# A change to a kernel

A Trainium2 kernel in Tile for eight cores. Each change is traced through the code before it is run; then its result is given, and at the end why.

## The inputs

From the reference program:

~~~python
D_MODEL = 2048
BATCH = 1
SEQ = 256
DEPTH = 2
CONV_DIM = D_MODEL // 2
CONV_GROUPS = 8
CONV_GROUP_DIM = CONV_DIM // CONV_GROUPS
CONV_WIDTH = 31
CONV_PAD = (CONV_WIDTH - 1) // 2
SGU_DIM = D_MODEL // 2
SGU_HEADS = 8
SGU_HEAD_DIM = SGU_DIM // SGU_HEADS
CHUNK = 128
IN_DIM = 2 * CONV_DIM + 2 * SGU_DIM
MIX_DIM = CONV_DIM + SGU_DIM
FNET_GROUPS = 8
FNET_GROUP_DIM = D_MODEL // FNET_GROUPS
D_FF = ((8 * D_MODEL + 3 * 256 - 1) // (3 * 256)) * 256
N_EVEN = (DEPTH + 1) // 2
N_ODD = DEPTH // 2
RMS_EPS = 1e-6
LN_EPS = 1e-5
kernel_name = "hybrid_conv_sgu_fnet_encoder"
_first_inputs = setup_float32
_narrow_inputs = setup_float32
~~~

The reference program's inputs, by name, type and shape, before any split over the cores:

~~~text
x: bfloat16 [1, 256, 2048]
mix_norm_g: bfloat16 [2, 2048]
ffn_norm_g: bfloat16 [2, 2048]
final_norm_g: bfloat16 [2048]
ab_w_in: bfloat16 [1, 2048, 4096]
conv_dw_w: bfloat16 [1, 31, 1024]
conv_dw_b: bfloat16 [1, 1024]
conv_ln_g: bfloat16 [1, 1024]
conv_ln_b: bfloat16 [1, 1024]
sgu_ln_g: bfloat16 [1, 1024]
sgu_ln_b: bfloat16 [1, 1024]
sgu_w: bfloat16 [1, 8, 128, 128]
sgu_b: bfloat16 [1, 8, 128]
ab_w_out: bfloat16 [1, 2048, 2048]
fnet_w_out: bfloat16 [1, 2048, 2048]
fnet_b_out: bfloat16 [1, 2048]
ffn_w_gate: bfloat16 [2, 2048, 5632]
ffn_w_up: bfloat16 [2, 2048, 5632]
ffn_w_down: bfloat16 [2, 5632, 2048]
~~~

## The kernel

This version passes the check below.

~~~python
import ml_dtypes
import numpy as np
import concourse.bass as bass
from concourse import mybir
AF = mybir.ActivationFunctionType
OP = mybir.AluOpType
AX = mybir.AxisListType
BF = mybir.dt.bfloat16
F32 = mybir.dt.float32
PSUM = bass.MemoryType.PSUM
G8 = [list(range(8))]
RMS_EPS = 1e-6
LN_EPS = 1e-5
D = 2048
FS = 704
def input_shard_spec():
    m = ("core_a", "core_b", "hbm")
    return {
        "x": (None, None, m),
        "mix_norm_g": (None, m),
        "ffn_norm_g": (None, m),
        "final_norm_g": (m,),
        "ab_w_in": (None, m, None),
        "conv_dw_w": (None, None, m),
        "conv_dw_b": (None, m),
        "conv_ln_g": (None, m),
        "conv_ln_b": (None, m),
        "sgu_ln_g": (None, m),
        "sgu_ln_b": (None, m),
        "sgu_w": (None, m, None, None),
        "sgu_b": (None, m, None),
        "ab_w_out": (None, None, m),
        "fnet_w_out": (None, None, m),
        "fnet_b_out": (None, m),
        "ffn_w_gate": (None, None, m),
        "ffn_w_up": (None, None, m),
        "ffn_w_down": (None, m, None),
    }
def _tables():
    ident = np.eye(128)
    center = 0.5 * (np.eye(128) - 1.0 / 128)
    n = np.arange(256)
    ang = 2 * np.pi * np.outer(n, n) / 256
    c, s = np.cos(ang) / 16, np.sin(ang) / 16
    dft = np.concatenate([c, s, -s], axis=1).reshape(2, 128, 768).transpose(1, 0, 2)
    return (
        np.concatenate([ident, center], axis=1).astype(ml_dtypes.bfloat16),
        np.ascontiguousarray(dft).astype(ml_dtypes.bfloat16),
    )
def kernel(tc, ins, outs):
    nc = tc.nc
    ins = {k: v[tuple(slice(None) for _ in v.shape)] for k, v in ins.items()}
    PE, ACT, DVE, POOL, SP = nc.tensor, nc.scalar, nc.vector, nc.gpsimd, nc.sync
    out = outs[0][0]
    x = ins["x"][0]
    t_id, t_dft = _tables()
    d_id = nc.inline_tensor(t_id, "tab_id")
    d_dft = nc.inline_tensor(t_dft, "tab_dft")
    import contextlib
    with contextlib.ExitStack() as es:
        def pool(name, **kw):
            return es.enter_context(tc.tile_pool(name=name, bufs=1, **kw))
        cst = pool("cst")
        wts = pool("wts")
        act = pool("act")
        rcv = pool("rcv")
        tmp = es.enter_context(tc.tile_pool(name="tmp", bufs=2))
        pm = es.enter_context(tc.tile_pool(name="pm", bufs=6, space=PSUM))
        pq = es.enter_context(tc.tile_pool(name="pq", bufs=2, space=PSUM))
        def mmps(name="mm"):
            return pm.tile([128, 512], F32, name=name, tag="mm")
        def smps(name="sm"):
            return pq.tile([128, 512], F32, name=name, tag="sm")
        es.enter_context(tc.manual_schedule())
        dep_info = mybir.DependencyInfo(mybir.DependencyClass.Sync, mybir.DependencyReason.DATA)
        gate = [None]
        def load(o, i):
            d = SP.dma_start(out=o, in_=i)
            if gate[0] is not None:
                tc.add_manual_dep(d.ins, gate[0].ins.name, dep_info, reason="exchange first")
            return d
        idt = cst.tile([128, 256], BF, name="idt")
        rowg = cst.tile([2, 128], BF, name="rowg")
        rowa = cst.tile([31, 128], BF, name="rowa")
        rowb = cst.tile([6, 128], BF, name="rowb")
        rowc = cst.tile([4, 128], BF, name="rowc")
        row1 = cst.tile([1, 768], BF, name="row1")
        sw = cst.tile([128, 128], BF, name="sw")
        xo = act.tile([128, 2, 256], BF, name="xo")
        win = [wts.tile([128, 2, 1024], BF, name=f"wi{g}", tag=f"wi{g}") for g in range(4)]
        rows = lambda ap: ap.rearrange("a (n p) -> (a n) p", p=128)
        load(xo[:], x.rearrange("(h p) f -> p h f", p=128))
        ACT.dma_start(out=idt[:], in_=d_id[:])
        POOL.dma_start(out=rowg[:], in_=rows(ins["mix_norm_g"][0:1]))
        POOL.dma_start(out=rowa[:], in_=ins["conv_dw_w"][0])
        wsrc = ins["ab_w_in"][0].rearrange("(n p) f -> p n f", p=128)
        for g, n in ((1, 512), (0, 1024), (3, 1024)):
            for c in range(0, 1024, n):
                load(win[g][:, :, c:c + n], wsrc[:, :, g * 1024 + c:g * 1024 + c + n])
        ident, center = idt[:, 0:128], idt[:, 128:256]
        def load_small():
            load(win[2][:], wsrc[:, :, 2048:3072])
            load(sw[:], ins["sgu_w"][0, 0])
            for i, key in enumerate(("conv_dw_b", "conv_ln_g", "conv_ln_b", "sgu_ln_g")):
                load(rowc[i:i + 1], ins[key])
            load(row1[:, 0:128], ins["sgu_b"][0])
            load(row1[:, 128:256], ins["sgu_ln_b"])
            load(rowb[0:2], rows(ins["mix_norm_g"][1:2]))
            load(rowb[2:6], rows(ins["ffn_norm_g"]))
        def load_sq(w, key, qs=range(4)):
            s = ins[key][0].rearrange("(n p) f -> p n f", p=128)
            for q in qs:
                load(w[:, q * 4:q * 4 + 4, :], s[:, q * 4:q * 4 + 4, :])
        wo = wts.tile([128, 16, 256], BF, name="wo")
        gus, wds = {}, {}
        for l in range(2):
            gus[l] = (wts.tile([128, 16, 2, 384], BF, name=f"gua{l}", tag="gua"),
                      wts.tile([128, 16, 704], BF, name=f"gub{l}", tag="gub"))
            wds[l] = ([wts.tile([128, D], BF, name=f"wd{l}_{k}", tag=f"wi{k}" if l == 1 and k < 4 else f"wd{l}_{k}") for k in range(5)],
                      wts.tile([128, D // 2], BF, name=f"wdt{l}"))
        def load_gu(l, part, js=(0, 1), qs=range(4)):
            lo, hi = ((0, 384), (384, 704))[part]
            for j in js:
                s = ins[("ffn_w_gate", "ffn_w_up")[j]][l].rearrange("(n p) f -> p n f", p=128)
                for q in qs:
                    k = slice(q * 4, q * 4 + 4)
                    load(gus[l][part][:, k, 384 * j:384 * j + 320] if part else gus[l][part][:, k, j, :], s[:, k, lo:hi])
        def load_d(l, ks, tail=True):
            s = ins["ffn_w_down"][l]
            for k in ks:
                load(wds[l][0][k][:], s[k * 128:(k + 1) * 128, :])
            if tail:
                load(wds[l][1][0:64, :], s[640:704, 0:1024])
                load(wds[l][1][64:128, :], s[640:704, 1024:2048])
        dft = cst.tile([128, 2, 768], BF, name="dft")
        wf = wts.tile([128, 16, 256], BF, name="wf")
        R = {}
        for name, shape, dt in (
            ("ya", [128, 2096], BF), ("yb", [128, 2096], BF), ("sst", [128, 8, 4], F32), ("st", [128, 8, 2], F32),
            ("x1a", [128, 2, 8, 128], BF), ("x1b", [128, 8, 256], BF), ("f0a", [128, 8, 1], F32), ("f0b", [128, 8, 1], F32),
            ("p0a", [128, 8, 256], BF), ("p0b", [128, 2, 8, 128], BF), ("m1a", [128, 8, 1], F32), ("m1b", [128, 8, 1], F32),
            ("f1a", [128, 8, 1], F32), ("f1b", [128, 8, 1], F32),
            ("oc", [48, 8, 131], F32),
        ):
            R[name] = rcv.tile(shape, dt, name="r_" + name)
        bufs = [t[:] for t in R.values()]
        for a, b, n in (("ya", "oa", 128), ("yb", "ob", 80)):
            R[b] = R[a][0:n, :].bitcast(F32).rearrange("p (r f) -> p r f", r=8)
            R[a] = R[a][:, 0:2048].rearrange("p (m r f) -> p m r f", m=2, r=8)
        flat = lambda k: R[k][:].rearrange("p m r f -> p (m r f)").rearrange("p (r f) -> p r f", r=8)
        names = [k for k in R if k not in ("ya", "yb", "x1a", "p0b")]
        for k, v in {"z0": "x1b", "z3": "p0a", "x3b": "x1b", "p1a": "p0a"}.items():
            R[k] = R[v][:]
            names.append(k)
        for k, v in {"z1": "x1a", "z2": "p0b", "fyb": "yb"}.items():
            R[k] = flat(v)
            names.append(k)
        for k, v, n in (("p1b", "p0b", 160), ("p1c", "x1a", 96)):
            R[k] = flat(v)[:, :, 0:n]
            names.append(k)
        for k, v in {"ya": "ya", "yb": "yb", "x1a": "x1a", "p0b": "p0b", "fya": "ya", "x3a": "x1a"}.items():
            for m in range(2):
                R[f"{k}{m}"] = R[v][:, m]
                names.append(f"{k}{m}")
        order = ("st z1 z0 z3 z2 sst ya1 ya0 yb1 yb0 x1a0 x1a1 x1b f0a f0b p0a p0b0 m1a p0b1 m1b "
                 "fya0 fya1 fyb x3a0 x3a1 x3b f1a f1b p1a p1b oa ob p1c oc").split()
        assert sorted(order) == sorted(names)
        cc = es.enter_context(tc.collective(replica_groups=G8, shared_outs=bufs, sems=10))
        sem = {k: cc.sems[i % 10] for i, k in enumerate(order)}
        def part(name, m, r):
            return R[f"{name}{m}"][:, r, :] if f"{name}{m}" in R else R[name][:, r, m * 128:(m + 1) * 128]
        def xchg(name, src, kind="repeat"):
            pat = "R p f -> S p R f" if kind == "repeat" else "R p S f -> S p R f"
            dst = R[name][:, :, :]
            inc = cc.remote_dma_broadcast_einops(dst, src, remote_sem=sem[name], **{kind: pat})
            cc.wait_inc(sem[name], inc, acquire=[dst])
        HN = ("a", "b")
        GN = ("a", "b", "c")
        ones = cst.tile([128, 128], F32, name="ones")
        onesb = cst.tile([128, 512], BF, name="onesb")
        nhalf = cst.tile([128, 4], F32, name="nhalf")
        ypad = act.tile([128, 286], BF, name="ypad")
        tlz = cst.tile([128, 2, 2, 128], BF, name="tlz")
        DVE.memset(onesb[:], 1.0)
        DVE.memset(ones[:], 1.0)
        DVE.memset(nhalf[:], -0.5)
        DVE.memset(ypad[:], 0.0)
        DVE.memset(tlz[:], 0.0)
        dum = cst.tile([1, 8], F32, name="dum")
        ACT.activation(dum[:], ones[0:1, 0:8], AF.Gelu)
        def rsqrt(o, v):
            POOL.tensor_tensor(out=o, in0=v, in1=nhalf[0:v.shape[0], 0:v.shape[-1]], op=OP.pow)
        def fill(n):
            ps = mmps("fl")
            for _ in range(n):
                PE.matmul(ps[:], lhsT=onesb[:, 0:128], rhs=onesb[:], start=True, stop=True)
        fill(4)
        psg0 = smps()
        PE.matmul(psg0[:, 0:2], lhsT=rowg[:], rhs=ident[0:2, 0:2], start=True, stop=True)
        cola = cst.tile([128, 2], F32, name="cola")
        colt = cst.tile([128, 31], BF, name="colt")
        coltf = cst.tile([128, 31], F32, name="coltf")
        DVE.tensor_copy(cola[:], psg0[:, 0:2])
        cm = act.tile([128, 31, 128], BF, name="cm")
        def build_cm(lo, hi):
            n = hi - lo
            DVE.tensor_tensor(out=cm[:, lo:hi, :], in0=center.unsqueeze(1).broadcast_to([128, n, 128]),
                              in1=colt[:, lo:hi].unsqueeze(2).broadcast_to([128, n, 128]), op=OP.mult)
        def act_cm(lo, hi):
            for k in range(lo, hi):
                ACT.activation(cm[:, k, :], center, AF.Copy, scale=coltf[:, k:k + 1])
        xT = act.tile([128, 2, 256], BF, name="xT")
        st0 = act.tile([128, 2], F32, name="st0")
        rs0 = act.tile([128, 2], F32, name="rs0")
        v0 = act.tile([128, 2], F32, name="v0")
        for h in range(2):
            jk = tmp.tile([128, 256], BF, name="jk", tag="jkb")
            ACT.activation(jk[:], xo[:, h, :], AF.Square, accum_out=st0[:, h:h + 1], scale=float(D) ** -0.5)
        for k in range(2):
            ps = mmps()
            for h in range(2):
                PE.matmul(ps[:, h * 128:(h + 1) * 128], lhsT=xo[:, h, k * 128:(k + 1) * 128],
                          rhs=ident, start=True, stop=True)
            if k == 0:
                DVE.tensor_scalar(xT[:, 0, :], ps[:, 0:256], cola[:, 0:1], None, OP.mult)
            else:
                ACT.activation(xT[:, 1, :], ps[:, 0:256], AF.Copy, scale=cola[:, 1:2])
        DVE.tensor_scalar(st0[:], st0[:], RMS_EPS / 8, None, OP.add)
        xchg("st", st0[:])
        zm = [p.tile([128, 8, 2, 128], BF, name=f"zm{g}", tag=t)
              for g, (p, t) in enumerate(((act, "pm0"), (act, "pm1"), (wts, "wd0_3"), (wts, "wd0_4")))]
        def z_part(g):
            last = None
            for i in range(4):
                ps = mmps()
                if g == 3:
                    h, c = i // 2, i % 2
                    for k in range(2):
                        PE.matmul(ps[:], lhsT=xT[:, k, h * 128:(h + 1) * 128], rhs=win[g][:, k, c * 512:(c + 1) * 512],
                                  start=(k == 0), stop=(k == 1))
                    o, src = zm[g][:, c * 4:c * 4 + 4, h, :], ps[:].rearrange("p (s f) -> p s f", s=4)
                else:
                    for s in range(2):
                        for k in range(2):
                            PE.matmul(ps[:, s * 256:(s + 1) * 256], lhsT=win[g][:, k, (i * 2 + s) * 128:(i * 2 + s + 1) * 128],
                                      rhs=xT[:, k, :], start=(k == 0), stop=(k == 1))
                    o, src = zm[g][:, i * 2:i * 2 + 2, :, :], ps[:].rearrange("p (s h f) -> p s h f", s=2, h=2)
                if i == 1:
                    DVE.tensor_copy(o, src)
                else:
                    last = ACT.copy(out=o, in_=src)
            xchg(f"z{g}", zm[g][:].rearrange("p s h f -> p s (h f)"), kind="rearrange")
            return last
        def z_sum(g):
            ps = mmps()
            for r in range(8):
                PE.matmul(ps[:, 0:256], lhsT=ident, rhs=R[f"z{g}"][:, r, :], start=(r == 0), stop=(r == 7))
            return ps
        gate[0] = z_part(1)
        load_small()
        load_sq(wo, "ab_w_out", (0,))
        psc = smps()
        PE.matmul(psc[:, 0:31], lhsT=rowa[:], rhs=ident[0:31, 0:31], start=True, stop=True)
        DVE.tensor_copy(colt[:], psc[:, 0:31])
        DVE.tensor_copy(coltf[:], psc[:, 0:31])
        DVE.tensor_reduce(v0[:], R["st"][:].rearrange("p r f -> p f r"), axis=AX.X, op=OP.add)
        rsqrt(rs0[:], v0[:])
        act_cm(0, 2)
        build_cm(2, 6)
        gate[0] = z_part(0)
        load_sq(wo, "ab_w_out", (1,))
        build_cm(6, 10)
        act_cm(10, 12)
        gate[0] = z_part(3)
        load_sq(wo, "ab_w_out", (2, 3))
        act_cm(16, 17)
        rb0 = act.tile([128, 256], F32, name="rb0")
        psr = smps()
        for h in range(2):
            dg = tmp.tile([128, 128], F32, name="dgf")
            DVE.tensor_scalar(dg[:], ident, rs0[:, h:h + 1], None, OP.mult)
            PE.matmul(psr[:, h * 128:(h + 1) * 128], lhsT=ones[:], rhs=dg[:], start=True, stop=True)
        DVE.tensor_copy(rb0[:], psr[:, 0:256])
        build_cm(12, 16)
        pg = z_sum(1)
        th = act.tile([128, 256], F32, name="th")
        DVE.tensor_tensor(out=th[:], in0=pg[:, 0:256], in1=rb0[:], op=OP.mult)
        ACT.activation(th[:], th[:], AF.Tanh, scale=0.5)
        DVE.scalar_tensor_tensor(th[:], th[:], 1.0, rb0[:], OP.add, OP.mult)
        gate[0] = z_part(2)
        pst = smps()
        PE.matmul(pst[:, 0:128], lhsT=sw[:], rhs=ident, start=True, stop=True)
        swT = cst.tile([128, 128], BF, name="swT")
        DVE.tensor_copy(swT[:], pst[:, 0:128])
        psc2 = smps()
        PE.matmul(psc2[:, 0:4], lhsT=rowc[:], rhs=ident[0:4, 0:4], start=True, stop=True)
        PE.matmul(psc2[:, 4:10], lhsT=rowb[:], rhs=ident[0:6, 0:6], start=True, stop=True)
        colb = cst.tile([128, 10], F32, name="colb")
        DVE.tensor_copy(colb[:], psc2[:, 0:10])
        gh = cst.tile([128, 2], F32, name="gh")
        DVE.tensor_scalar(gh[:], colb[:, 1:3], 0.5, None, OP.mult)
        bcol = cst.tile([128, 1], BF, name="bcol")
        DVE.tensor_scalar(bcol[:], colb[:, 0:1], 2.0, None, OP.mult)
        build_cm(17, 24)
        pa_ = z_sum(0)
        DVE.tensor_tensor(out=ypad[:, 15:271], in0=pa_[:, 0:256], in1=th[:], op=OP.mult)
        pv = z_sum(3)
        vg = act.tile([128, 256], F32, name="vg")
        sst = act.tile([128, 4], F32, name="sst")
        for h in range(2):
            hs = slice(h * 128, (h + 1) * 128)
            ACT.activation(vg[:, hs], pv[:, hs], AF.Gelu, scale=rs0[:, h:h + 1], accum_out=sst[:, h:h + 1])
        build_cm(24, 28)
        for h in range(2):
            hs = slice(h * 128, (h + 1) * 128)
            jk = tmp.tile([128, 128], F32, name="jk2", tag="jkb")
            gate[0] = DVE.scalar_tensor_tensor(jk[:], vg[:, hs], 1.0 / 1024, vg[:, hs], OP.mult, OP.mult,
                                               accum_out=sst[:, 2 + h:3 + h])
        xchg("sst", sst[:])
        load_gu(0, 0, (0,), (0, 1, 2))
        build_cm(28, 31)
        psb = smps()
        PE.matmul(psb[0:1, 0:128], lhsT=bcol[:], rhs=center, start=True, stop=True)
        PE.matmul(psb[0:1, 128:256], lhsT=onesb[:, 0:1], rhs=swT[:], start=True, stop=True)
        brow = cst.tile([1, 128], BF, name="brow")
        srow = cst.tile([1, 128], F32, name="srow")
        lbrow = cst.tile([1, 128], F32, name="lbrow")
        ACT.copy(out=brow[:], in_=psb[0:1, 0:128])
        ACT.copy(out=srow[:], in_=psb[0:1, 128:256])
        ACT.copy(out=lbrow[:], in_=row1[:, 128:256])
        xc = act.tile([128, 256], BF, name="xc")
        cs = act.tile([128, 2], F32, name="cs")
        crs = act.tile([128, 2], F32, name="crs")
        cv = act.tile([128, 2], F32, name="cv")
        ss = act.tile([128, 4], F32, name="ss")
        sm = act.tile([128, 4], F32, name="sm2")
        sv = act.tile([128, 2], F32, name="sv")
        srs = act.tile([128, 2], F32, name="srs")
        vn = act.tile([128, 256], BF, name="vn")
        mx = act.tile([128, 256], F32, name="mx")
        us = act.tile([128, 256], F32, name="us")
        uT = act.tile([128, 256], BF, name="uT")
        ym = [act.tile([128, 2, 128], BF, name=f"ym{h}") for h in range(2)]
        sbias = cst.tile([128, 128], F32, name="sbias")
        def conv(h, pc, lo, hi):
            for k in range(lo, hi):
                PE.matmul(pc[:, 0:128], lhsT=ypad[:, h * 128 + k:h * 128 + k + 128], rhs=cm[:, k, :],
                          start=(k == 0), stop=False)
            if hi == 31:
                PE.matmul(pc[:, 0:128], lhsT=onesb[0:1, 0:128], rhs=brow[:], start=False, stop=True)
        def conv_norm(h, pc):
            hs = slice(h * 128, (h + 1) * 128)
            jk = tmp.tile([128, 128], BF, name="jk3", tag="jkb")
            ACT.activation(jk[:], pc[:, 0:128], AF.Square, accum_out=cs[:, h:h + 1])
            DVE.tensor_scalar(cv[:, h:h + 1], cs[:, h:h + 1], 1.0 / 128, LN_EPS, OP.mult, OP.add)
            DVE.tensor_copy(xc[:, hs], pc[:, 0:128])
            rsqrt(crs[:, h:h + 1], cv[:, h:h + 1])
        def conv_scale(h):
            hs = slice(h * 128, (h + 1) * 128)
            dg = tmp.tile([128, 128], BF, name="dg")
            DVE.tensor_scalar(dg[:], ident, crs[:, h:h + 1], None, OP.mult)
            pt = smps()
            PE.matmul(pt[:, 0:128], lhsT=xc[:, hs], rhs=dg[:], start=True, stop=True)
            return pt
        def conv_out(h, pt):
            qh = tmp.tile([128, 128], F32, name="qh", tag="sg")
            tq = tmp.tile([128, 128], F32, name="tq", tag="sgt")
            ACT.activation(tq[:], pt[:, 0:128], AF.Tanh, scale=gh[:, 0:1], bias=gh[:, 1:2])
            DVE.tensor_scalar(qh[:], pt[:, 0:128], gh[:, 0:1], gh[:, 1:2], OP.mult, OP.add)
            return DVE.scalar_tensor_tensor(ym[h][:, 0, :], tq[:], 1.0, qh[:], OP.add, OP.mult)
        pc0 = mmps()
        conv(0, pc0, 0, 31)
        psB = smps()
        PE.matmul(psB[:, 0:128], lhsT=onesb[0:1, 0:128], rhs=row1[:, 0:128], start=True, stop=False)
        PE.matmul(psB[:, 0:128], lhsT=lbrow[:], rhs=srow[:], start=False, stop=True)
        DVE.tensor_reduce(ss[:], R["sst"][:].rearrange("p r f -> p f r"), axis=AX.X, op=OP.add)
        DVE.scalar_tensor_tensor(sm[:, 0:2], ss[:, 0:2], 1.0 / 1024 ** 2, ss[:, 0:2], OP.mult, OP.mult)
        DVE.tensor_tensor(out=sv[:], in0=ss[:, 2:4], in1=sm[:, 0:2], op=OP.subtract)
        DVE.tensor_scalar(sv[:], sv[:], 0.0, LN_EPS, OP.max, OP.add)
        rsqrt(srs[:], sv[:])
        DVE.tensor_scalar(sm[:, 2:4], ss[:, 0:2], 1.0 / 1024, None, OP.mult)
        conv_norm(0, pc0)
        pu = z_sum(2)
        ACT.copy(out=sbias[:], in_=psB[:, 0:128])
        for h in range(2):
            hs = slice(h * 128, (h + 1) * 128)
            DVE.tensor_scalar(vn[:, hs], vg[:, hs], sm[:, 2 + h:3 + h], srs[:, h:h + 1], OP.subtract, OP.mult)
        pc1 = mmps()
        conv(1, pc1, 0, 6)
        pt0 = conv_scale(0)
        DVE.tensor_tensor(out=us[:], in0=pu[:, 0:256], in1=rb0[:], op=OP.mult)
        ACT.activation(uT[:, 0:128], us[:, 0:128], AF.Gelu)
        pmx = mmps()
        for h in range(2):
            hs = slice(h * 128, (h + 1) * 128)
            PE.matmul(pmx[:, hs], lhsT=vn[:, hs], rhs=swT[:], start=True, stop=True)
        conv(1, pc1, 6, 31)
        def sgu_mix(h):
            hs = slice(h * 128, (h + 1) * 128)
            DVE.scalar_tensor_tensor(mx[:, hs], pmx[:, hs], colb[:, 3:4], sbias[:], OP.mult, OP.add)
        def sgu_out(h):
            hs = slice(h * 128, (h + 1) * 128)
            return DVE.tensor_tensor(out=ym[h][:, 1, :], in0=mx[:, hs], in1=uT[:, hs], op=OP.mult)
        sgu_mix(0)
        sgu_out(0)
        xchg("ya1", ym[0][:, 1, :])
        gate[0] = conv_out(0, pt0)
        ACT.activation(uT[:, 128:256], us[:, 128:256], AF.Gelu)
        xchg("ya0", ym[0][:, 0, :])
        load_gu(0, 0, (0,), (3,))
        sgu_mix(1)
        sgu_out(1)
        xchg("yb1", ym[1][:, 1, :])
        conv_norm(1, pc1)
        ACT.activation(dum[:], ones[0:1, 0:8], AF.Silu)
        fill(2)
        def out_banks():
            a0, a1, b = mmps(), mmps(), mmps()
            return [[a0[:, 0:128], a1[:, 0:128]], [b[:, 0:128], b[:, 128:256]]], b
        px, pxb = out_banks()
        def w_out(h, m, ks, w=wo, src="y", last=15):
            for k in ks:
                PE.matmul(px[h][m], lhsT=w[:, k, m * 128:(m + 1) * 128], rhs=k_block(src + HN[h], k),
                          start=False, stop=(k == last))
        def k_block(name, k):
            return part(name, k // 8, k % 8) if name[0] == "y" else part(name, k % 2, k // 2)
        for h, m in ((0, 0), (0, 1)):
            PE.matmul(px[h][m], lhsT=xo[:, h, m * 128:(m + 1) * 128], rhs=ident, start=True, stop=False)
        for m in range(2):
            w_out(0, m, range(8, 16), last=7)
        pt1 = conv_scale(1)
        gate[0] = ACT.activation(ym[1][:, 0, :], pt1[:, 0:128], AF.Silu, scale=colb[:, 1:2], bias=colb[:, 2:3])
        xchg("yb0", ym[1][:, 0, :])
        hi = act.tile([128, 2, 2, 128], BF, name="hi")
        lo = act.tile([128, 2, 2, 128], BF, name="lo")
        hi2 = act.tile([128, 2, 2, 128], BF, name="hi2", tag="th")
        lo2 = act.tile([128, 2, 2, 128], BF, name="lo2", tag="mx")
        v3 = lambda ap: ap.rearrange("p (m t) -> p m t", m=2)
        def parts(h, px, pxb):
            return [(slice(m, m + 1), px[0][m]) for m in range(2)] if h == 0 else [(slice(0, 2), pxb[:, 0:256])]
        def send_normed(h, gcol, px, pxb, xname, ready=lambda m: None):
            msg = tmp.tile([128, 2, 128], BF, name="msg")
            sq = tmp.tile([128, 2, 128], BF, name="sq")
            for ms, ap in parts(h, px, pxb):
                n = ms.stop - ms.start
                ready(ms)
                src = ap.rearrange("p (m t) -> p m t", m=n)
                last = DVE.tensor_tensor(out=msg[:, ms], in0=src,
                                         in1=colb[:, gcol + ms.start:gcol + ms.stop].unsqueeze(2).broadcast_to([128, n, 128]),
                                         op=OP.mult)
                xchg(f"{xname}{ms.start}" if h == 0 else xname, msg[:, ms].rearrange("p m t -> p (m t)"))
                ACT.activation(sq[:, ms], src, AF.Square)
            return sq, last
        def send_stat(sq, stat_name):
            ps = smps()
            for m in range(2):
                PE.matmul(ps[:, 0:1], lhsT=sq[:, m, :], rhs=onesb[:, 0:1], start=(m == 0), stop=(m == 1))
            sc = tmp.tile([128, 1], F32, name="sc")
            last = DVE.tensor_scalar(sc[:], ps[:, 0:1], 1.0 / D, RMS_EPS / 8, OP.mult, OP.add)
            xchg(stat_name, sc[:])
            return last
        def split(h, hi, lo, px, pxb):
            for ms, ap in parts(h, px, pxb):
                src = ap.rearrange("p (m t) -> p m t", m=ms.stop - ms.start)
                ACT.copy(out=hi[:, h, ms], in_=src)
                DVE.tensor_tensor(out=lo[:, h, ms], in0=src, in1=hi[:, h, ms], op=OP.subtract)
        def stat_r(name):
            s = tmp.tile([128, 1], F32, name="str")
            DVE.tensor_reduce(s[:], R[name][:].rearrange("p r f -> p f r"), axis=AX.X, op=OP.add)
            r = tmp.tile([128, 1], F32, name="rr")
            rsqrt(r[:], s[:])
            return r
        def r_bcast(names):
            dgs, rbs = [], []
            for name in names:
                r = stat_r(name)
                dg = tmp.tile([128, 128], F32, name="dgf")
                DVE.tensor_scalar(dg[:], ident, r[:], None, OP.mult)
                dgs.append(dg)
            ps = smps()
            for i, dg in enumerate(dgs):
                PE.matmul(ps[:, i * 128:(i + 1) * 128], lhsT=ones[:], rhs=dg[:], start=True, stop=True)
            for i in range(2):
                rb = tmp.tile([128, 128], F32, name="rb")
                DVE.tensor_copy(rb[:], ps[:, i * 128:(i + 1) * 128])
                rbs.append(rb)
            return rbs
        sqs = []
        sq, gate[0] = send_normed(0, 6, px, pxb, "x1a", lambda ms: w_out(0, ms.start, range(8), last=7))
        sqs.append(sq)
        load_gu(0, 0, (1,), (0,))
        for m in range(2):
            PE.matmul(px[1][m], lhsT=xo[:, 1, m * 128:(m + 1) * 128], rhs=ident, start=(m == 0), stop=False)
            w_out(1, m, range(8, 16), last=99)
        for m in range(2):
            w_out(1, m, range(8), last=7 if m else 99)
        sq, gate[0] = send_normed(1, 6, px, pxb, "x1b")
        sqs.append(sq)
        send_stat(sqs[0], "f0a")
        split(0, hi, lo, px, pxb)
        def early0():
            gate[0] = send_stat(sqs[1], "f0b")
            split(1, hi, lo, px, pxb)
            load_gu(0, 0, (1,), (1, 2, 3))
            load_gu(0, 1)
            load_d(0, range(5))
            load(dft[:], d_dft[:])
            load_sq(wf, "fnet_w_out")
            load(row1[:, 256:512], ins["final_norm_g"].rearrange("(a d) -> a d", a=1))
            load(row1[:, 512:768], ins["fnet_b_out"])
        KS = list(range(0, 16, 2)) + list(range(1, 16, 2))
        def ffn(l, xr, fr, groups, early, mid):
            ga, gb = gus[l]
            wdm, wdt = wds[l]
            hT = act.tile([128, 2, 5, 128], BF, name=f"hT{l}", tag="cm")
            rbs = []
            def evac(fb, h, ps):
                rb = rbs[h]
                if fb < 5:
                    gs = tmp.tile([128, 2, 128], F32, name="gs")
                    DVE.tensor_tensor(out=gs[:], in0=v3(ps[:, 0:256]),
                                      in1=rb[:].unsqueeze(1).broadcast_to([128, 2, 128]), op=OP.mult)
                    sg = tmp.tile([128, 128], F32, name="sg")
                    ACT.activation(sg[:], gs[:, 0, :], AF.Silu)
                    DVE.tensor_tensor(out=hT[:, h, fb, :], in0=sg[:], in1=gs[:, 1, :], op=OP.mult)
                else:
                    gs = tmp.tile([128, 128], F32, name="gst")
                    DVE.tensor_tensor(out=gs[:], in0=ps[:, 0:128], in1=rb[:], op=OP.mult)
                    sg = tmp.tile([128, 128], F32, name="sgt")
                    ACT.activation(sg[64:128, :], gs[0:64, :], AF.Silu)
                    DVE.tensor_tensor(out=tlz[64:128, h, 1, :], in0=sg[64:128, :], in1=gs[64:128, :], op=OP.mult)
                    ACT.copy(out=tlz[0:64, h, 0, :], in_=tlz[64:128, h, 1, :])
            def mm_gu(fb, h, ps, j):
                w = lambda k: (ga[:, k, j, fb * 128:(fb + 1) * 128] if fb < 3 else
                               gb[:, k, 384 * j + (fb - 3) * 128:384 * j + (fb - 2) * 128])
                for n, k in enumerate(range(16) if j else KS):
                    PE.matmul(ps[:, j * 128:(j + 1) * 128], lhsT=w(k),
                              rhs=k_block(xr + HN[h], k), start=(n == 0), stop=(n == 15))
            for fbs in ((0, 1, 2), (3, 4)):
                if fbs[0]:
                    POOL.tensor_copy(gb[:, :, 320:384], gb[:, :, 640:704])
                pp = {}
                for h in range(2):
                    for fb in fbs:
                        pp[fb, h] = mmps()
                        mm_gu(fb, h, pp[fb, h], 0)
                        if fb == 0 and h == 0:
                            early()
                for h in range(2):
                    for fb in fbs:
                        mm_gu(fb, h, pp[fb, h], 1)
                        if not rbs:
                            rbs.extend(r_bcast([fr + n for n in HN]))
                        evac(fb, h, pp[fb, h])
                    if fbs[0]:
                        ps = mmps()
                        for k in range(16):
                            PE.matmul(ps[:, 0:128], lhsT=gb[:, k, 256:384], rhs=k_block(xr + HN[h], k),
                                      start=(k == 0), stop=(k == 15))
                        evac(5, h, ps)
            for gi, (h, lo_, hi_) in enumerate(groups):
                n = hi_ - lo_
                name = f"p{l}{GN[gi]}"
                cut = name + "0" in R
                msg = act.tile([128, 2, 8, n] if cut else [128, 8, 2, n], BF, name=f"pm{l}{gi}", tag=f"pm{gi}")
                slots = (lambda j, s0: msg[:, j, s0:s0 + 2, :]) if cut else (lambda j, s0: msg[:, s0:s0 + 2, j, :])
                for it in range(4):
                    jj, q = it // 2, it % 2
                    banks = [mmps(), mmps()]
                    for i, b in enumerate(banks):
                        for u in range(2):
                            m = i * 8 + (q * 2 + u) * 2 + jj
                            o = b[:, u * 128:u * 128 + n]
                            for k in range(5):
                                PE.matmul(o, lhsT=wdm[k][:, m * 128:(m + 1) * 128],
                                          rhs=hT[:, h, k, lo_:hi_], start=(k == 0), stop=False)
                            c = (m % 8) * 128
                            PE.matmul(o, lhsT=wdt[:, c:c + 128], rhs=tlz[:, h, i, lo_:hi_], start=False, stop=True)
                    ACT.copy(out=slots(jj, q * 2), in_=v3(banks[0][:, 0:256])[:, :, 0:n])
                    last = DVE.tensor_copy(slots(jj, 4 + q * 2), v3(banks[1][:, 0:256])[:, :, 0:n])
                    if q == 1 and cut:
                        xchg(f"{name}{jj}", msg[:, jj], kind="rearrange")
                    if (gi, it) in mid:
                        mid[gi, it](last)
                if not cut:
                    xchg(name, msg[:].rearrange("p s m t -> p s (m t)"), kind="rearrange")
                if (gi, 4) in mid:
                    mid[gi, 4]()
        cdg = cst.tile([128, 2, 512], BF, name="cdg")
        uv = act.tile([128, 2, 512], BF, name="uv", tag="xT")
        dftr = act.tile([128, 768], BF, name="dftr", tag="ypad")
        puv = [None, None]
        gfin = cst.tile([128, 256], F32, name="gfin")
        xb = []
        def sum_b(m):
            ps = xb[m][:, 0:128]
            for r in range(8):
                PE.matmul(ps, lhsT=ident, rhs=part("p0b", m, r), start=False, stop=(r == 7))
            ACT.activation(sqf[1][:, m], ps, AF.Square)
            ACT.copy(out=hi2[:, 1, m], in_=ps)
        def fourier_in(h, xs, sq):
            last = send_stat(sq, "m1" + HN[h])
            puv[h] = mmps()
            for m in range(2):
                PE.matmul(puv[h][:], lhsT=hi2[:, h, m, :], rhs=cdg[:, m, :], start=(m == 0), stop=(m == 1))
            for m, v in enumerate(xs):
                DVE.tensor_tensor(out=lo2[:, h, m], in0=v, in1=hi2[:, h, m], op=OP.subtract)
            return last
        xa, xr = us, th
        def sum_a(lo_, hi_):
            for c in range(lo_, hi_):
                c = slice(c * 64, (c + 1) * 64)
                DVE.tensor_reduce(xa[:, c], R["p0a"][:, :, c].rearrange("p r f -> p f r"), axis=AX.X, op=OP.add)
        def mid_cdg(last):
            DVE.tensor_tensor(out=v3(xr[:]), in0=hi[:, 0], in1=lo[:, 0], op=OP.add)
            for m in range(2):
                DVE.tensor_scalar(cdg[:, m, :], dft[:, m, 0:512], colb[:, 4 + m:5 + m], None, OP.mult)
        def mid_l0(last):
            gate[0] = None
            load_gu(1, 0, (0,), (0,))
            gate[0] = last
            load_gu(1, 0, (0,), (1,))
        def mid_l1(last):
            gate[0] = last
            load_gu(1, 0, (0,), (2, 3))
            sum_a(1, 3)
        sqf = []
        def mid_xa(last):
            sum_a(3, 4)
            DVE.tensor_tensor(out=xa[:], in0=xa[:], in1=xr[:], op=OP.add)
        def mid_in(last):
            for h in range(2):
                sqf.append(tmp.tile([128, 2, 128], BF, name="sq"))
            ACT.copy(out=hi2[:, 0], in_=v3(xa[:]))
            ACT.activation(sqf[0][:], v3(xa[:]), AF.Square)
            xb.extend([mmps(), mmps()])
            for m, ps in enumerate(xb):
                for t in (hi, lo):
                    PE.matmul(ps[:, 0:128], lhsT=ident, rhs=t[:, 1, m, :], start=(t is hi), stop=False)
            psg = smps()
            PE.matmul(psg[:, 0:256], lhsT=onesb[0:1, 0:128], rhs=row1[:, 256:512], start=True, stop=True)
            sum_b(0)
            gate[0] = fourier_in(0, [xa[:, 0:128], xa[:, 128:256]], sqf[0])
            load_gu(1, 0, (1,), (0,))
            DVE.tensor_copy(gfin[:], psg[:, 0:256])
        ffn(0, "x1", "f0", [(0, 0, 128), (1, 0, 128)], early0,
                    {(0, 1): mid_cdg, (0, 3): mid_l0, (1, 0): lambda last: sum_a(0, 1), (1, 1): mid_l1,
                     (1, 2): mid_xa, (1, 3): mid_in})
        fill(1)
        sum_b(1)
        r = stat_r("m1a")
        gate[0] = fourier_in(1, [ps[:, 0:128] for ps in xb], sqf[1])
        load_gu(1, 0, (1,), (1,))
        ACT.activation(uv[:, 0, :], puv[0][:], AF.Copy, scale=r[:])
        ACT.copy(out=uv[:, 1, :], in_=puv[1][:])
        px, pxb = out_banks()
        for m in range(2):
            for t in (hi2, lo2):
                PE.matmul(px[0][m], lhsT=ident, rhs=t[:, 0, m, :], start=(t is hi2), stop=False)
            PE.matmul(px[0][m], lhsT=row1[:, 512 + m * 128:640 + m * 128], rhs=onesb[0:1, 0:128], start=False, stop=False)
        pf = [[smps(), smps()], mmps()]
        pfv = [[t[:, 0:128] for t in pf[0]], [pf[1][:, m * 128:(m + 1) * 128] for m in range(2)]]
        fm = [tmp.tile([128, 2, 128], BF, name="fm") for h in range(2)]
        def seq_dft(h, t, m, d, start, stop):
            for p in range(2):
                PE.matmul(pfv[h][m], lhsT=uv[:, t, p * 256 + m * 128:p * 256 + (m + 1) * 128],
                          rhs=d[:, p * 512 + h * 128:p * 512 + (h + 1) * 128], start=start and p == 0, stop=stop and p == 1)
        for m in range(2):
            seq_dft(0, 0, m, dft[:, 0, :], True, False)
        fill(3)
        r = stat_r("m1b")
        for h in range(2):
            for o in (0, 512):
                c = slice(o + h * 128, o + (h + 1) * 128)
                if h == 0:
                    DVE.tensor_scalar(dftr[:, c], dft[:, 1, c], r[:], None, OP.mult)
                else:
                    ACT.activation(dftr[:, c], dft[:, 1, c], AF.Copy, scale=r[:])
        for h in range(2):
            for m in range(2):
                if h == 1:
                    seq_dft(1, 0, m, dft[:, 0, :], True, False)
                seq_dft(h, 1, m, dftr, False, True)
                if h == 0:
                    if m == 0:
                        DVE.tensor_copy(fm[0][:, 0], pfv[0][0])
                    else:
                        ACT.copy(out=fm[0][:, 1], in_=pfv[0][1])
                    xchg(f"fya{m}", fm[0][:, m])
        gate[0] = ACT.copy(out=fm[1][:], in_=v3(pf[1][:, 0:256]))
        xchg("fyb", fm[1][:].rearrange("p m t -> p (m t)"))
        load_gu(1, 0, (1,), (2,))
        for t in (hi2, lo2):
            PE.matmul(pxb[:, 0:256], lhsT=ident, rhs=t[:, 1].rearrange("p m t -> p (m t)"), start=(t is hi2), stop=False)
        for m in range(2):
            PE.matmul(px[1][m], lhsT=row1[:, 512 + m * 128:640 + m * 128], rhs=onesb[0:1, 0:128], start=False, stop=False)
        fill(1)
        sqs = []
        for m in range(2):
            w_out(0, m, range(0, 16, 2), wf, "fy")
        sq, gate[0] = send_normed(0, 8, px, pxb, "x3a", lambda ms: w_out(0, ms.start, range(1, 16, 2), wf, "fy"))
        sqs.append(sq)
        for m in range(2):
            w_out(1, m, range(16), wf, "fy", last=15 if m else 99)
        sq, gate[0] = send_normed(1, 8, px, pxb, "x3b")
        sqs.append(sq)
        send_stat(sqs[0], "f1a")
        split(0, hi, lo, px, pxb)
        def early1():
            gate[0] = send_stat(sqs[1], "f1b")
            split(1, hi, lo, px, pxb)
            load_gu(1, 0, (1,), (3,))
            load_gu(1, 1)
            load_d(1, range(5))
        def final_sum(gi):
            h, lo_, hi_ = fgroups[gi]
            n = hi_ - lo_
            pr = R["p1" + GN[gi]]
            msg = tmp.tile([n, 131], F32, name=f"om{gi}", tag="om")
            om = msg[:, 0:128].bitcast(BF)
            jk = tmp.tile([n, 256], BF, name="jk4", tag="jkb")
            sc = msg[:, 128:131]
            DVE.memset(sc[:, 2:3], RMS_EPS / 8)
            banks = xc_ if gi == 2 else [mmps(), mmps()]
            for m, ps in enumerate(banks):
                if gi == 2:
                    break
                for t in (hi, lo):
                    PE.matmul(ps[0:n, 0:128], lhsT=t[:, h, m, lo_:hi_], rhs=ident, start=(t is hi), stop=False)
            if gi == 1:
                xc_.extend([mmps(), mmps()])
                for m, ps in enumerate(xc_):
                    for t in (hi, lo):
                        PE.matmul(ps[0:128 - hi_, 0:128], lhsT=t[:, h, m, hi_:128], rhs=ident, start=(t is hi), stop=False)
            for m, ps in enumerate(banks):
                for r in range(8):
                    PE.matmul(ps[0:n, 0:128], lhsT=pr[:, r, m * n:(m + 1) * n], rhs=ident, start=False, stop=(r == 7))
            for m, ps in enumerate(banks):
                c = slice(m * 128, (m + 1) * 128)
                ACT.activation(jk[:, c], ps[0:n, 0:128], AF.Square, accum_out=sc[:, m:m + 1], scale=float(D) ** -0.5)
                DVE.tensor_tensor(out=om[:, c], in0=ps[0:n, 0:128], in1=gfin[0:n, c], op=OP.mult)
            xchg("o" + GN[gi], msg[:])
        outs_, xc_ = {}, []
        def final_r(gi):
            h, lo_, hi_ = fgroups[gi]
            n = hi_ - lo_
            s = tmp.tile([n, 1], F32, name="fs")
            DVE.tensor_reduce(s[:], R["o" + GN[gi]][:, :, 128:131], axis=AX.XY, op=OP.add)
            rf = tmp.tile([n, 1], F32, name="rf")
            rsqrt(rf[:], s[:])
            outs_[gi] = rf, act.tile([n, 8, 256], BF, name=f"ot{gi}", tag="cm" if gi == 1 else f"ot{gi}")
        def scale_d(gi, lo_, hi_):
            rf, ot = outs_[gi]
            DVE.tensor_scalar(ot[:, lo_:hi_, :], R["o" + GN[gi]][:, lo_:hi_, 0:128].bitcast(BF), rf[:], None, OP.mult)
        def scale_a(gi, lo_, hi_):
            rf, ot = outs_[gi]
            ACT.activation(ot[:, lo_:hi_, :], R["o" + GN[gi]][:, lo_:hi_, 0:128].bitcast(BF), AF.Copy, scale=rf[:])
        def store(gi, g0, g1, eng):
            h, lo_, hi_ = fgroups[gi]
            eng.dma_start(out=out[h * 128 + lo_:h * 128 + hi_, g0 * 256:g1 * 256],
                          in_=outs_[gi][1][:, g0:g1, :].rearrange("p r f -> p (r f)"))
        fgroups = [(0, 0, 128), (1, 0, 80), (1, 80, 128)]
        ffn(1, "x3", "f1", fgroups, early1,
            {(1, 4): lambda: final_sum(0)})
        final_r(0)
        final_sum(1)
        scale_a(0, 0, 1)
        scale_d(0, 1, 4)
        scale_d(0, 4, 6)
        final_sum(2)
        scale_a(0, 6, 8)
        store(0, 0, 8, SP)
        final_r(1)
        final_r(2)
        scale_d(1, 0, 3)
        scale_a(1, 3, 5)
        scale_d(1, 5, 7)
        scale_a(1, 7, 8)
        store(1, 0, 8, SP)
        for g, eng in ((0, SP), (4, ACT)):
            scale_d(2, g, g + 3)
            scale_a(2, g + 3, g + 4)
            store(2, g, g + 4, eng)
~~~

## The check

Each version is built for the chip and then run in the instruction-level simulator with its race detector on. The run must end, and the outputs must be finite and agree with the reference within bounds. A version can fail by a data race, a semaphore race, a deadlock, NaN or inf, wrong values, a read of memory that it has not written, or a refusal by the build. The simulator fills memory that was never written with NaN and refuses most reads of bytes that still belong to an earlier tile. Tile gives a tile its slot at its first write; tiles of one tag take their slots in the order in which the code first writes them, while other ready work may be reordered; a deadlock over slots is found when the kernel is built. The race detector takes semaphore waits and drains, with what follows from them, as order. Queue order serves between TensorE's matmuls and transposes, except in the row-tile case below; on another engine it does not order a compute instruction's write after an earlier compute instruction's read, whatever the distance. It also counts as data races, when nothing orders them, two engines on one PSUM bank and 32-partition quadrant, reads included; two matmuls from different row tiles of one tiling mode into one bank and quadrant; and two Pool instructions in which different Q7 cores both read or both write the same 16 partitions, the cores being counted from each operand's start partition. A wait on an engine's compute instruction covers its earlier compute instructions. Most reads of SBUF or PSUM bytes last written under another tensor's name are refused, padding included.

## Change 1, to the kernel above

~~~diff
--- before.py
+++ after.py
@@ -577,7 +577,8 @@
                             c = (m % 8) * 128
                             PE.matmul(o, lhsT=wdt[:, c:c + 128], rhs=tlz[:, h, i, lo_:hi_], start=False, stop=True)
                     ACT.copy(out=slots(jj, q * 2), in_=v3(banks[0][:, 0:256])[:, :, 0:n])
-                    last = DVE.tensor_copy(slots(jj, 4 + q * 2), v3(banks[1][:, 0:256])[:, :, 0:n])
+                    o, src = slots(jj, 4 + q * 2), v3(banks[1][:, 0:256])[:, :, 0:n]
+                    last = ACT.copy(out=o, in_=src) if gi == 2 and it < 3 else DVE.tensor_copy(o, src)
                     if q == 1 and cut:
                         xchg(f"{name}{jj}", msg[:, jj], kind="rearrange")
                     if (gi, it) in mid:
@@ -611,6 +612,14 @@
             for c in range(lo_, hi_):
                 c = slice(c * 64, (c + 1) * 64)
                 DVE.tensor_reduce(xa[:, c], R["p0a"][:, :, c].rearrange("p r f -> p f r"), axis=AX.X, op=OP.add)
+        x3r = act.tile([128, 256], F32, name="x3r", tag="vg")
+        identf = act.tile([128, 256], F32, name="identf", tag="rb0")
+        def mid_xr(last):
+            DVE.tensor_tensor(out=v3(x3r[:]), in0=hi[:, 0], in1=lo[:, 0], op=OP.add)
+            DVE.tensor_copy(identf[:, 0:128], ident)
+        def mid_x3(last):
+            sum_a(3, 4)
+            DVE.tensor_tensor(out=xa[:], in0=xa[:], in1=x3r[:], op=OP.add)
         def mid_cdg(last):
             DVE.tensor_tensor(out=v3(xr[:]), in0=hi[:, 0], in1=lo[:, 0], op=OP.add)
             for m in range(2):
@@ -722,19 +731,19 @@
             sc = msg[:, 128:131]
             DVE.memset(sc[:, 2:3], RMS_EPS / 8)
             banks = xc_ if gi == 2 else [mmps(), mmps()]
-            for m, ps in enumerate(banks):
-                if gi == 2:
-                    break
-                for t in (hi, lo):
-                    PE.matmul(ps[0:n, 0:128], lhsT=t[:, h, m, lo_:hi_], rhs=ident, start=(t is hi), stop=False)
+            if gi == 0:
+                for m, ps in enumerate(banks):
+                    PE.matmul(ps[:, 0:128], lhsT=xa[:, m * 128:(m + 1) * 128], rhs=identf[:, 0:128], start=True, stop=True)
             if gi == 1:
                 xc_.extend([mmps(), mmps()])
-                for m, ps in enumerate(xc_):
-                    for t in (hi, lo):
-                        PE.matmul(ps[0:128 - hi_, 0:128], lhsT=t[:, h, m, hi_:128], rhs=ident, start=(t is hi), stop=False)
-            for m, ps in enumerate(banks):
-                for r in range(8):
-                    PE.matmul(ps[0:n, 0:128], lhsT=pr[:, r, m * n:(m + 1) * n], rhs=ident, start=False, stop=(r == 7))
+                for b, a, e in ((banks, lo_, hi_), (xc_, hi_, 128)):
+                    for m, ps in enumerate(b):
+                        for t in (hi, lo):
+                            PE.matmul(ps[0:e - a, 0:128], lhsT=t[:, h, m, a:e], rhs=ident, start=(t is hi), stop=False)
+            if gi:
+                for m, ps in enumerate(banks):
+                    for r in range(8):
+                        PE.matmul(ps[0:n, 0:128], lhsT=pr[:, r, m * n:(m + 1) * n], rhs=ident, start=False, stop=(r == 7))
             for m, ps in enumerate(banks):
                 c = slice(m * 128, (m + 1) * 128)
                 ACT.activation(jk[:, c], ps[0:n, 0:128], AF.Square, accum_out=sc[:, m:m + 1], scale=float(D) ** -0.5)
@@ -761,16 +770,18 @@
                           in_=outs_[gi][1][:, g0:g1, :].rearrange("p r f -> p (r f)"))
         fgroups = [(0, 0, 128), (1, 0, 80), (1, 80, 128)]
         ffn(1, "x3", "f1", fgroups, early1,
-            {(1, 4): lambda: final_sum(0)})
+            {(0, 1): mid_xr, (1, 2): lambda last: sum_a(0, 1), (1, 3): lambda last: sum_a(1, 2),
+             (2, 0): lambda last: sum_a(2, 3), (2, 1): mid_x3})
+        final_sum(0)
+        final_sum(1)
         final_r(0)
-        final_sum(1)
-        scale_a(0, 0, 1)
-        scale_d(0, 1, 4)
-        scale_d(0, 4, 6)
         final_sum(2)
-        scale_a(0, 6, 8)
+        scale_d(0, 0, 3)
+        scale_a(0, 3, 5)
+        final_r(1)
+        scale_d(0, 5, 7)
+        scale_a(0, 7, 8)
         store(0, 0, 8, SP)
-        final_r(1)
         final_r(2)
         scale_d(1, 0, 3)
         scale_a(1, 3, 5)
~~~

### Trace

**Step 1, the diff in order.**
- `ffn`: the second evacuation copy of `banks[1]` moves to ACT when `gi == 2 and it < 3`. It touches `msg` of `p1c` and one "mm" bank.
- New tiles: `x3r` (tag "vg") and `identf` (tag "rb0"), both [128, 256] F32. `mid_xr` writes `x3r` and `identf[:, 0:128]`. `mid_x3` runs `sum_a(3, 4)` and adds `x3r` to `xa`.
- `final_sum`: group 0 becomes one fp32 matmul per m of `xa` with `identf`. Group 1's seeding of `banks` and `xc_` is merged. The r loop runs only for `gi` nonzero.
- Tail: `final_sum(0)` moves from hook (1, 4) to after `ffn`. The hooks become (0,1), (1,2), (1,3), (2,0), (2,1). `final_r`, `scale_*` and the store of group 0 are reordered.

**Step 2, the ACT copies.** For `gi` 2, n = 48 and "p1c0" is not in `R`, so `msg` is [128, 8, 2, 48]. `slots(0, 4)` is `msg[:, 4:6, 0, :]`, [128, 2, 48]; the source `v3(...)[:, :, 0:48]` has the same shape. ACT may read PSUM and write SBUF. Trips it = 0, 1, 2 use ACT; it = 3 uses DVE. Layer 0 has only groups 0 and 1 and keeps DVE.

**Step 3, tags.** `vg` is last read in the `vn` lines, and `rb0` in the `us` product. Both precede the FFNs, and both slots hold 1024 bytes per partition, as the new tiles do. First writes come at hook (0,1) of `ffn(1, ...)`, after the old tiles' accessors. `identf` columns 128:256 are never written; the only read is `identf[:, 0:128]`. Space does not grow.

**Step 4, why not `xr`?** `xr` is `th`, whose slot `hi2` took over. The new path uses `x3r`, so no dead tile is read. `xa` is `us`, which no other tile names as a tag. Its layer-0 readers (the ACT copy and Square, the `lo2` subtractions) precede the new writes, and tile tracking orders them.

**Step 5, does `sum_a` read p1a's data?** `R["p1a"]` is `R["p0a"][:]`, the same tile, and `wait_inc(..., acquire=[dst])` for `p1a` is called at the end of group 0. The first `sum_a` follows at (1, 2). Slices: (1,2) columns 0:64, (1,3) 64:128, (2,0) 128:192, (2,1) 192:256. All 256 are written before `mid_x3` adds. Nothing later writes p0a.

**Step 6, values.** The `p1a` message is `p s (m t)`, so `xa[p, m*128+t]` is the sum over ranks. `x3r` is `hi[:, 0] + lo[:, 0]` in the same (m, t) layout. `split(0, ...)` of layer 1 is issued before `ffn(1, ...)`, and `hi`, `lo` half 0 are not rewritten afterwards. The matmul computes `lhsT.T @ rhs`: tokens on partitions, features on columns, as the old identity accumulation gave. Both operands are fp32, as with `ones` and `dgf`. `start=True, stop=True` clears and overwrites, and `xa` already holds the sum over ranks, so no r loop is needed.

**Step 7, does the removed PE read of p1a expose x1a?** `p1c` lands in the bytes of `x3a`: `R["p1c"]` is `flat("x1a")[:, :, 0:96]`. A peer must finish its x3a matmuls before another core's `p1c` write. Formerly `final_sum(0)` at (1, 4) put p1a-reading matmuls on PE before group 2. Now PE has no such wait there. The `p1c` send needs all of `msg`, though, including the it = 3 piece written by DVE. On DVE that copy stands behind `sum_a` at (1,2) to (2,1), whose wait needs p1a from every core. VectorE's queue is strict FIFO and the wait stalls it, so the it = 3 copy starts only after p1a arrived. Each peer sends p1a after its group-0 products, which follow its x3a products. The bound `it < 3` keeps exactly this DVE link, so the ordering survives.

**Step 8, other landings.** `oa` reuses ya (last `fya`), and `ob` reuses yb (last `fyb`). The `oa` send depends on `final_sum(0)`, thus on `xa`, thus on p1a from all; peers consumed `fya` and `fyb` before sending p1a. `ob` depends on p1b from all, sent later still. `oc` has its own buffer.

**Step 9, semaphores.** Indices: p1a 28, p1b 29, oa 30, ob 31, p1c 32, oc 33, giving sems 8, 9, 0, 1, 2, 3. `p1c` is now called before `oa`, but they use different sems (2 and 0). Sem 2 was last used by `fyb`, whose wait precedes a peer's p1a, and step 7 puts that before any `p1c` increment. Sem 0 (`fya0`) and sem 1 (`fya1`) have the same chain. The engine that issues a send is not printed.

**Step 10, PSUM slots.** "mm" has 6. After `ffn`: group 0 takes 2, group 1's `banks` 2, `xc_` 2. First writes follow that order: group 0 matmuls, then the loop `(banks, ...), (xc_, ...)`. Earlier holders are evacuated by copies already in the queues. `xc_` stays open until `final_sum(2)`, and no "mm" tile is requested in between. Seeds: `banks` uses a:e = 0:80, `xc_` 80:128 with 48 rows; `start` falls on `hi`, and each m has its own bank.

**Step 11, tmp slots.** "om" has 2 slots for om0, om1, om2; om2's memset waits for om0's send, which needs no later DVE work. `rf` and `fs` are written in order 0, 1, 2. `final_r(2)` needs rf0 free, and its last reader `scale_a(0, 7, 8)` stands before it. `ot1` takes tag "cm" at `scale_d(1, 0, 3)`, after hT1's last matmul. No cycle appears.

**Step 12, cross-core deadlock.** DVE stalls at (1,2) for p1a, whose sends need only each core's (0,3) copies, earlier in the queue. `final_r(0)` waits for `oa`, sent after `final_sum(0)` everywhere. Both close.

**Step 13, hooks and coverage.** No key (x, 4) remains for `ffn(1)`, and all lambdas take `last`. Group 0 scaling covers 0:3, 3:5, 5:7, 7:8 before `store(0, 0, 8, SP)`.

**Step 14, weighing.** No fault was found. The riskiest new access is the remote `p1c` write over x3a after the PE read of p1a left its place; `if gi == 2 and it < 3 else DVE.tensor_copy(o, src)` closes it by keeping the last piece behind `sum_a`. The forecast is a pass, with residual doubt over the unprinted collective internals.

Verdict before the run: it passes the check (chance of passing: 88 in 100).

### Result

The version passed the check.

## Why change 1 passed

A near version deadlocked:

~~~text
concourse.bass_interp.DeadlockException: Deadlock detected!
Tile hi2_596 (needed by I-1408, InstTensorCopy from kernel.py::638) is waiting for a slot of tag 'th' of pool 'act' (bufs=1); all of that tag's slots are held by th_337.
If the tiles on a line above must be live at the same time, raise bufs= for their tag or give some of them another tag.
Core 0, ins I-1409, InstActivation from kernel.py::639 deadlocked waiting for instruction I-1408, InstTensorCopy from kernel.py::638 to start in instruction I-1409
Core 0, ins I-1426, InstActivation from kernel.py::600 deadlocked waiting for instruction I-1409, InstActivation from kernel.py::639 to start in instruction I-1426
[cut]
~~~

From that version to this one:

~~~diff
--- before.py
+++ after.py
@@ -613,9 +613,14 @@
                 c = slice(c * 64, (c + 1) * 64)
                 DVE.tensor_reduce(xa[:, c], R["p0a"][:, :, c].rearrange("p r f -> p f r"), axis=AX.X, op=OP.add)
+        x3r = act.tile([128, 256], F32, name="x3r", tag="vg")
+        identf = act.tile([128, 256], F32, name="identf", tag="rb0")
         def mid_xr(last):
+            DVE.tensor_tensor(out=v3(x3r[:]), in0=hi[:, 0], in1=lo[:, 0], op=OP.add)
+            DVE.tensor_copy(identf[:, 0:128], ident)
+        def mid_x3(last):
+            sum_a(3, 4)
+            DVE.tensor_tensor(out=xa[:], in0=xa[:], in1=x3r[:], op=OP.add)
+        def mid_cdg(last):
             DVE.tensor_tensor(out=v3(xr[:]), in0=hi[:, 0], in1=lo[:, 0], op=OP.add)
-            DVE.tensor_copy(mx[:, 0:128], ident)
-        def mid_cdg(last):
-            mid_xr(last)
             for m in range(2):
                 DVE.tensor_scalar(cdg[:, m, :], dft[:, m, 0:512], colb[:, 4 + m:5 + m], None, OP.mult)
@@ -729,5 +734,5 @@
             if gi == 0:
                 for m, ps in enumerate(banks):
-                    PE.matmul(ps[:, 0:128], lhsT=xa[:, m * 128:(m + 1) * 128], rhs=mx[:, 0:128], start=True, stop=True)
+                    PE.matmul(ps[:, 0:128], lhsT=xa[:, m * 128:(m + 1) * 128], rhs=identf[:, 0:128], start=True, stop=True)
             if gi == 1:
                 xc_.extend([mmps(), mmps()])
@@ -767,5 +772,5 @@
         ffn(1, "x3", "f1", fgroups, early1,
             {(0, 1): mid_xr, (1, 2): lambda last: sum_a(0, 1), (1, 3): lambda last: sum_a(1, 2),
-             (2, 0): lambda last: sum_a(2, 3), (2, 1): mid_xa})
+             (2, 0): lambda last: sum_a(2, 3), (2, 1): mid_x3})
         final_sum(0)
         final_sum(1)
~~~

The easiest place to break was the tile in which layer 1 keeps its own sum of `hi` and `lo`. `xr` is `th`, and `hi2` is made with `tag="th"` in a pool of `bufs=1`. A tile's slot is released only after all its accessors, so an access to `th` that stands, by data or by the fixed engine order, behind `hi2`'s first write in `mid_in` closes a cycle.

The near version has such accesses: in `ffn(1, ...)` `mid_xr` writes `xr` and `mid_xa` reads it. Hence the message: `hi2_596`, needed by I-1408 (likely `ACT.copy(out=hi2[:, 0], ...)`), waits for the slot held by `th_337`, and I-1409 stands behind it. `mx[:, 0:128]`, read in `final_sum(0)`, has the same flaw against `lo2` (`tag="mx"`); the printed message does not reach it.

In the passing version `x3r = act.tile(..., tag="vg")` and `identf = act.tile(..., tag="rb0")` take slots whose old tiles are finished: `vg` is last read for `vn`, `rb0` for `us`. `mid_x3` reads `x3r` and `final_sum(0)` reads `identf`, so the last accesses of `th` and `mx` come before the first writes of `hi2` and `lo2`. The slot rule comes from Tile's release and the message.

The trace in hindsight. Steps 3 and 4 decide it: they place the last reads of `vg` and `rb0` before the FFNs, and note that `hi2` took over `th`. Step 4 feared only that a "dead tile is read" and did not say that Tile would refuse such an access with a slot deadlock at build. The last step ranks the `p1c` landing as riskiest; the near run shows that the slots were the nearer danger. Recounted and right: semaphores 8, 9, 0, 1, 2, 3 for indices 28 to 33, six "mm" slots after `ffn`, four 64-column slices. The pass settles step 9's doubt about the unprinted engine that issues sends, for the checker only; the same order on a chip is not run.

To carry over. When a change reads or writes an old tile at a later point, check whether another tile with that tag in a `bufs=1` pool is first written in between: the old tile then keeps the slot, and if its late access depends on that first write or stands behind work that does, the build deadlocks. A new tile under a tag whose last user is already finished avoids it.
